# A change to a kernel

A Trainium2 kernel in Tile. Each change is traced through the code before it is run; then its result is given, and at the end why.

## The inputs

From the reference program:

~~~python
D_MODEL = 1024
BATCH = 1
SEQ = 2048
DEPTH = 1
GRID_W = 64
CTX_LEN = 256
MIX_DIM = D_MODEL
ATT_DIM = MIX_DIM // 2
CONV_DIM = MIX_DIM - ATT_DIM
HEAD_DIM = 64
N_HEADS = ATT_DIM // HEAD_DIM
NA_ROWS = 8
NA_COLS = 16
CONV_WIDTH = 31
D_FF = 4 * D_MODEL
IN_PROJ_DIM = 3 * ATT_DIM + 2 * CONV_DIM
N_MOD = 6
ROPE_BASE = 10000.0
EPS = 1e-6
kernel_name = 'hymba_na_conformer_dit_block'
_drawn_inputs = setup_inputs
def setup_inputs(seed: int = 0) -> dict:
    key = jax.random.key(seed)
    ks = jax.random.split(key, 18)
    n = jax.random.normal
    return {
        'x': n(ks[0], (BATCH, SEQ, D_MODEL), jnp.float32),
        'c': n(ks[1], (BATCH, D_MODEL), jnp.float32),
        'ctx': n(ks[2], (BATCH, CTX_LEN, D_MODEL), jnp.float32),
        'c_ctx': n(ks[3], (D_MODEL,), jnp.float32),
        'w_ada': n(ks[4], (DEPTH, D_MODEL, N_MOD * D_MODEL), jnp.float32) * (0.5 * D_MODEL ** -0.5),
        'b_ada': 0.02 * n(ks[5], (DEPTH, N_MOD * D_MODEL), jnp.float32),
        'norm1_g': 1.0 + 0.02 * n(ks[6], (DEPTH, D_MODEL), jnp.float32),
        'norm2_g': 1.0 + 0.02 * n(ks[7], (DEPTH, D_MODEL), jnp.float32),
        'w_in': n(ks[8], (DEPTH, D_MODEL, IN_PROJ_DIM), jnp.float32) * D_MODEL ** -0.5,
        'dw_kernel': n(ks[9], (DEPTH, CONV_WIDTH, CONV_DIM), jnp.float32) * CONV_WIDTH ** -0.5,
        'dw_bias': 0.02 * n(ks[10], (DEPTH, CONV_DIM), jnp.float32),
        'conv_ln_g': 1.0 + 0.02 * n(ks[11], (DEPTH, CONV_DIM), jnp.float32),
        'conv_ln_b': 0.02 * n(ks[12], (DEPTH, CONV_DIM), jnp.float32),
        'rpb': 0.5 * n(ks[13], (DEPTH, N_HEADS, 2 * NA_ROWS - 1, 2 * NA_COLS - 1), jnp.float32),
        'w_out': n(ks[14], (DEPTH, MIX_DIM, D_MODEL), jnp.float32) * MIX_DIM ** -0.5,
        'w_mlp1': n(ks[15], (DEPTH, D_MODEL, D_FF), jnp.float32) * D_MODEL ** -0.5,
        'w_mlp2': n(ks[16], (DEPTH, D_FF, D_MODEL), jnp.float32) * D_FF ** -0.5,
        'final_g': 1.0 + 0.02 * n(ks[17], (D_MODEL,), jnp.float32),
    }
def setup_inputs(seed=0):
    import zlib
    import numpy as np
    out = dict(_drawn_inputs(seed))
    spreads = {}
    factors = {'ctx': 3.104,
     'norm1_g': 8.0,
     'norm2_g': 15.718,
     'dw_bias': 24.769,
     'conv_ln_g': 36.202,
     'conv_ln_b': 39.105,
     'rpb': 7.564,
     'final_g': 22.438}
    for name, (base, spread) in spreads.items():
        noise = np.random.default_rng([zlib.crc32(name.encode()), seed]).standard_normal(out[name].shape)
        drawn = base * np.exp(spread * noise) if base else spread * noise
        out[name] = __import__('jax').numpy.asarray(drawn.astype(out[name].dtype))
    for name, factor in factors.items():
        out[name] = (out[name] * factor).astype(out[name].dtype)
    return out
~~~

## The kernel

This version passes the check below. Parts that the changes do not touch are left out, as marked.

~~~python
from collections import deque
from contextlib import ExitStack
import numpy as np
import concourse.bass as bass
import concourse.tile as tile
from concourse import mybir
from concourse.masks import make_identity
from concourse._compat import with_exitstack
F32 = mybir.dt.float32
F32R = mybir.dt.float32r
BF16 = mybir.dt.bfloat16
AF = mybir.ActivationFunctionType
ALU = mybir.AluOpType
PSUM = bass.MemoryType.PSUM
DRAM = bass.MemoryType.DRAM
P = 128
D = 1024
S = 2048
CTX = 256
ROWS, W = 32, 64
HD = 64
FF = 4096
CW = 31
PAD = CW // 2
NKR, NKC = 8, 16
NEG = -1e30
EPS = 1e-6
KD = D // P
BLK = 1024
NB = S // BLK
@with_exitstack
def hybrid_layer(ctx: ExitStack, tc: tile.TileContext, a: dict, out: bass.AP):
    nc = tc.nc
    TE, VE, SE, GE, SY = nc.tensor, nc.vector, nc.scalar, nc.gpsimd, nc.sync
    const = ctx.enter_context(tc.tile_pool(name="const", bufs=1))
    ring = ctx.enter_context(tc.tile_pool(name="ring", bufs=1))
    ps = ctx.enter_context(tc.tile_pool(name="ps", bufs=1, space=PSUM))
    dr = ctx.enter_context(tc.tile_pool(name="dr", bufs=1, space=DRAM))
    def psA(name):
        return ps.tile([P, 1024], F32, tag="A", bufs=4, name=name)
    def raw(name):
        return ring.tile([P, 1024], F32, tag="R", bufs=4, name=name)
    def wtile(name):
        return ring.tile([P, 1024], F32R, tag="W", bufs=8, name=name)
    def ttile(name):
        return ring.tile([P, 4096], F32R, tag="T", bufs=4, name=name)
    def gtile(shape, dt, name):
        return ring.tile(shape, dt, tag="G", bufs=4, name=name)
    def f(t):
        return t.bitcast(F32)
    def split_w(src_ap, kdim, name, pool_w=wtile):
        r = raw(name + "r")
        rv = r.rearrange("p (k n) -> p k n", k=kdim)
        for d, s in src_ap(rv):
            SY.dma_start(d, s)
        h, l = pool_w(name + "h"), pool_w(name + "l")
        SE.copy(h, r)
        GE.tensor_tensor(l, r, f(h), ALU.subtract)
        return h, l
    def mm3(outp, lh, ll, rh, rl, start, stop):
        TE.matmul(outp, lh, rh, start=start, stop=False)
        TE.matmul(outp, lh, rl, start=False, stop=False)
        TE.matmul(outp, ll, rh, start=False, stop=stop)
    q_d = dr.tile([4, 2, 2, P, S], F32, name="q_d")
    k_d = dr.tile([4, P, S + CTX], F32, name="k_d")
    v_d = dr.tile([S + CTX, 2 * 512], F32, name="v_d")
    at_d = dr.tile([4, P, S], F32, name="at_d")
    cv_d = dr.tile([4, P, S], F32, name="cv_d")
    xn_d = dr.tile([S, D], F32, name="xn_d")
    xm_d = dr.tile([S // 2, D], F32, name="xm_d")
    xc_d = dr.tile([CTX, D], F32, name="xc_d")
    g_d = dr.tile([4, D], F32, name="g_d")
    rp_d = dr.tile([120, 96], F32, name="rp_d")
    ZL = 120 * 96 + 96
    z_d = dr.tile([32 * ZL + 16384], F32, name="z_d")
    tf_d = dr.tile([8, 2, 32, 15 * 40], F32, name="tf_d")
    ti_d = dr.tile([8, 2, 32, 14 * 40], F32, name="ti_d")
    ident = const.tile([P, P], F32, name="ident")
    ones = const.tile([P, P], F32, name="ones")
    ones512 = const.tile([P, P], F32, name="ones512")
    epst = const.tile([P, 1], F32, name="epst")
    NV = 28
    vcol = const.tile([P, NV], F32, name="vcol")
    dwk = const.tile([P, 4, CW], F32, name="dwk")
    sil = const.tile([P, 16], F32, name="sil")
    rst = const.tile([P, 16], F32, name="rst")
    ip = ExitStack()
    pa = ip.enter_context(tc.tile_pool(name="pa", bufs=1))
    def rstd_of(dst, ss, n=D):
        SE.activation(dst, ss, AF.Sqrt, bias=epst, scale=1.0 / n)
        VE.reciprocal(dst, dst)
    vrow = gtile([P, P], F32, "vrow")
    VE.memset(vrow, 0.0)
    def kp(ap):
        return ap.rearrange("(k p) -> k p", p=P)
    rows = [(0, 8, kp(a["c"][0])), (8, 8, kp(a["c_ctx"])), (16, 4, kp(a["dw_bias"][0])),
# ... lines 97 to 114 left out
    silb = pa.tile([P, KD, P], F32, tag="m1", bufs=1, name="silb")
    VE.tensor_copy(silb.rearrange("p k (j n) -> p k j n", j=2),
                   sil.rearrange("p (j k) -> p k j", j=2).unsqueeze(3).broadcast_to([P, KD, 2, 64]))
    silh = pa.tile([P, KD, P], F32R, tag="cos", name="silh")
    sill = pa.tile([P, KD, P], F32R, tag="sin", name="sill")
# ... lines 120 to 122 left out
    def x_tile(name):
        return pa.tile([P, D], F32, tag="x", bufs=4, name=name)
# ... lines 125 to 127 left out
    gb = pa.tile([P, D], F32, tag="H", bufs=4, name="gb")
    dwr = gtile([CW, 512], F32, "dwr")
    SE.dma_start(dwr, a["dw_kernel"][0])
    for hf in (1, 0):
# ... lines 132 to 134 left out
    for kp_ in range(KD // 2):
        wt = ring.tile([P, 2, 2048], F32, tag="T", bufs=4, name=f"wa{kp_}")
# ... lines 137 to 161 left out
    def norm_mod(tiles, A, B, name, sq=None):
        n = len(tiles)
        ss = pa.tile([P, 4], F32, tag="ss", bufs=2, name=name + "ss")
        for i, xt in enumerate(tiles):
            jk = gtile([P, D], BF16, f"{name}j{i}")
            SE.activation(jk, xt, AF.Square, accum_out=ss[:, i:i + 1])
        rstd_of(ss[:, 0:n], ss[:, 0:n])
        def mod(i, eng=GE):
            xt = tiles[i]
            VE.scalar_tensor_tensor(xt, xt, ss[:, i:i + 1], A, ALU.mult, ALU.mult)
            eng.tensor_tensor(xt, xt, B, ALU.add)
        return mod
    def trans(xt, dh, dl, name):
        pt = psA(name)
        for k in range(KD):
            TE.transpose(pt[:, k * P:(k + 1) * P], xt[:, k * P:(k + 1) * P], ident)
        ptv = pt.rearrange("p (k n) -> p k n", k=KD)
        SE.copy(dh, ptv)
        VE.tensor_tensor(dl, ptv, f(dh), ALU.subtract)
    def new_T(name):
        th, tl = ttile(name + "h"), ttile(name + "l")
        return tuple(t.rearrange("p (k n) -> p k n", k=KD) for t in (th, tl))
    Ar = pa.tile([P, D], F32, name="Ar")
    Br = pa.tile([P, D], F32, name="Br")
# ... lines 186 to 196 left out
    Ac = pa.tile([P, D], F32, tag="acc", bufs=2, name="Ac")
    Bc = pa.tile([P, D], F32, tag="acc", bufs=2, name="Bc")
# ... lines 199 to 201 left out
    def bias_tables():
        rp = pa.tile([120, 96], F32, name="rp")
# ... lines 204 to 206 left out
        cm = pa.tile([64, 40], F32, name="cm")
        SY.dma_start(cm, a["colmask"])
        neg = pa.tile([64, 120], F32, name="neg")
# ... lines 210 to 213 left out
        for q in range(8):
            tb = pa.tile([64, 15, 40], F32, tag="cp", bufs=1, name=f"tb{q}")
# ... lines 216 to 225 left out
        for hf in range(2):
# ... lines 227 to 232 left out
        for hf in range(2):
            def src(rv, hf=hf):
                o = 0
                res = []
                for c0, n in segs:
                    res.append((rv[:, :, o:o + n],
                                w_in[hf * 512:(hf + 1) * 512, c0:c0 + n].rearrange("(k p) n -> p k n", p=P)))
                    o += n
                return res
            ws.append(split_w(src, 4, f"{name}_{hf}"))
        def get(k, sl):
            h, l = ws[k // 4]
            kk = k % 4
            return (h.rearrange("p (k n) -> p k n", k=4)[:, kk, sl],
                    l.rearrange("p (k n) -> p k n", k=4)[:, kk, sl])
        return get
    bg, bgp, pe_todo, pe_later = deque(), deque(), [], []
    def pump(nv, npool):
        for q, n in ((bg, nv), (bgp, npool)):
            for _ in range(n):
                if q:
                    q.popleft()()
    halo = pa.tile([P, 4, 2 * PAD], F32, name="halo")
    def conv(b, ct, Ht):
# ... lines 257 to 260 left out
        def first():
            acc = pa.tile([P, 1040], F32, tag="acc", bufs=2, name=f"acc{b}_{ct}")[:, 0:n]
            box["a"] = acc
            if on_pool:
                SE.activation(acc, Ht[:, 0:n], AF.Identity, bias=dwb[:, ct:ct + 1], scale=dwk[:, ct, 0:1])
            else:
                VE.tensor_scalar(acc, Ht[:, 0:n], dwk[:, ct, 0:1], dwb[:, ct:ct + 1], ALU.mult, ALU.add)
        def tap(j):
            acc = box["a"]
            if on_pool:
                pr = pa.tile([P, 1040], F32, tag="cp", bufs=1, name=f"cp{b}_{j}")[:, 0:n]
                SE.activation(pr, Ht[:, j:j + n], AF.Copy, scale=dwk[:, ct, j:j + 1])
                GE.tensor_tensor(acc, acc, pr, ALU.add)
            else:
                VE.scalar_tensor_tensor(acc, Ht[:, j:j + n], dwk[:, ct, j:j + 1], acc, ALU.mult, ALU.add)
            if j == CW - 1:
                SY.dma_start(cv_d[ct][:, t0:t0 + n], acc)
# ... lines 278 to 281 left out
    def ada_chunk(ch):
        box = {}
        def load(k):
            r = raw(f"wr{ch}_{k}")
            SY.dma_start(r, wada[k * P:(k + 1) * P, ch * D:(ch + 1) * D])
            box[k] = r
        def step(k):
            if k == 0:
                box["a"] = pa.tile([P, D], F32, tag="ada", bufs=1, name=f"ada{ch}")
# ... lines 291 to 302 left out
        def finish():
# ... lines 304 to 308 left out
            br = pa.tile([1, D], F32, tag="m1", bufs=1, name=f"br{ch}")
# ... lines 310 to 318 left out
    TH = [T0, None]
    def load_x_half(b, hf):
        tiles = []
        for i in range(4):
            if b == 0 and i < 3:
                xt = pa.tile([P, D], F32, tag="H", bufs=4, name=f"x{b}{hf}{i}")
            elif b == 0:
                xt = pa.tile([P, D], F32, tag="ada", bufs=1, name=f"x{b}{hf}{i}")
# ... lines 327 to 335 left out
    def trans_half(tiles, b, hf):
        T = new_T(f"t{b}{hf}")
        for i, xt in enumerate(tiles):
            sl = slice(i * P, (i + 1) * P)
            trans(xt, T[0][:, :, sl], T[1][:, :, sl], f"tr{b}{hf}{i}")
        TH[hf] = T
# ... lines 342 to 354 left out
    def ctxT(k, sl):
        return cth[k // 4][:, k % 4, sl], cth[2 + k // 4][:, k % 4, sl]
    def rope_store(b, sec, gq, hf, pt):
        nm = f"{b}{sec}{gq}{hf}"
# ... lines 359 to 362 left out
        qs = pa.tile([P, 2, 512], F32, tag="qs", bufs=1, name="qs" + nm)
        sw = gtile([P, 2, 512], F32, "sw" + nm)
        m1 = pa.tile([P, 2, 512], F32, tag="m1", bufs=1, name="m1" + nm)
        SE.activation(qs, ps2, AF.Copy, scale=(HD ** -0.5 if sec == "q" else 1.0))
# ... lines 367 to 377 left out
        for u, src in ((0, qs), (1, m1)):
# ... lines 379 to 385 left out
            for j in range(2):
                for hd in range(2):
                    for z, t in ((0, h), (1, l)):
                        SY.dma_start(
                            q_d[gq * 2 + j, hd, u][z * 64:z * 64 + 64, :].rearrange("p (h n) -> p h n", h=2)[
                                :, :, r0 * 32:r0 * 32 + 256],
                            f(t)[hd * 64:hd * 64 + 64, j])
    def v_tiles(gets, rows_, wget, gv, nm):
        pt = psA("pv" + nm)
        for i, get in enumerate(gets):
# ... lines 396 to 406 left out
    wnext = load_win(groups[0][3], "w0")
    adas = {ch: ada_chunk(ch) for ch in (2, 3, 4, 5)}
    RATE = {"u": (8, 3), "q": (6, 0), "k": (6, 1), "v": (7, 3)}
    NG = len(groups)
    for gi, (b, kind, idx, _) in enumerate(groups):
# ... lines 412 to 416 left out
        if kind == "u" and idx == 0:
            cosT = pa.tile([P, BLK], F32, tag="cos", name=f"cos{b}")
            sinT = pa.tile([P, BLK], F32, tag="sin", name=f"sin{b}")
# ... lines 420 to 422 left out
        if b == NB - 1 and kind == "q":
            xd = pa.tile([P, D], F32, tag="ada", bufs=1, name=f"xd{idx}")
            SY.dma_start(xd, xc_d[idx * P:(idx + 1) * P, :])
        if b == NB - 1 and kind == "v":
            v_tiles([lambda k, t=t: ctxT(k, slice(t * P, (t + 1) * P)) for t in range(2)], [S, S + P],
                    wget, idx, f"c{idx}")
        for hf in range(2):
            thv, tlv = TH[hf] if TH[hf] else (None, None)
            if kind == "u":
                ct = idx
                if hf == 0:
                    Ht = pa.tile([P, 1072], F32, tag="H", bufs=4, name=f"H{b}{ct}")
                    Hts[ct] = Ht
                    if b == 0:
                        GE.memset(Ht[:, 0:PAD], 0.0)
                    else:
                        VE.tensor_copy(Ht[:, 0:2 * PAD], halo[:, ct, :])
                        GE.memset(Ht[:, 2 * PAD + BLK:3 * PAD + BLK], 0.0)
                Ht = Hts[ct]
                o0 = PAD if b == 0 else 2 * PAD
                pt = psA(f"pu{b}{ct}{hf}")
                nq = 2 if gi == 0 and hf == 0 else 1
                for q_ in range(nq):
                    w_ = 512 // nq
                    for jj in (1, 0):
                        for k in range(KD):
                            lh, ll = wget(k, slice(jj * P, (jj + 1) * P))
                            mm3(pt[:, jj * 512 + q_ * w_:jj * 512 + (q_ + 1) * w_], lh, ll,
                                thv[:, k, q_ * w_:(q_ + 1) * w_], tlv[:, k, q_ * w_:(q_ + 1) * w_],
                                k == 0, k == KD - 1)
                sg = gtile([P, 512], F32, f"sg{b}{ct}{hf}")
                SE.activation(sg, pt[:, 512:1024], AF.Sigmoid)
                VE.tensor_tensor(Ht[:, o0 + hf * 512:o0 + (hf + 1) * 512], pt[:, 0:512], sg, ALU.mult)
                if hf == 1:
                    if b == 0:
                        VE.tensor_copy(halo[:, ct, :], Ht[:, PAD + BLK - 2 * PAD:PAD + BLK])
                    conv(b, ct, Ht)
            elif kind in "qk":
                pt = psA(f"p{kind}{b}{idx}{hf}")
                for j in range(2):
# ... lines 463 to 465 left out
                rope_store(b, kind, idx, hf, pt)
            else:
                for t2 in range(2):
                    def getter(tt, thv=thv, tlv=tlv):
                        sl = slice(tt * P, (tt + 1) * P)
                        return lambda k: (thv[:, k, sl], tlv[:, k, sl])
                    row = b * BLK + hf * 512 + t2 * 256
                    v_tiles([getter(2 * t2), getter(2 * t2 + 1)], [row, row + P], wget, idx, f"{b}{idx}{hf}{t2}")
            if gi == 0 and hf == 0:
                trans_half(xt1, 0, 1)
            if kind == "v" and idx == 1 and b + 1 < NB:
                if hf == 0:
                    trans_half(pend.pop("x"), b + 1, 0)
                    pend["x"] = load_x_half(b + 1, 1)
                else:
                    TH[1] = None
            if b > 0 and kind == "u" and idx == 0 and hf == 0:
                trans_half(pend.pop("x"), b, 1)
            if gi == 0 and hf == 1:
                ts_ = []
                for i in range(2):
# ... lines 487 to 490 left out
                for i in range(2):
                    mod(i)
                    SY.dma_start(xc_d[i * P:(i + 1) * P, :], ts_[i])
            if gi == 3 and hf == 0:
                bias_tables()
            todo, pe_todo[:] = list(pe_later), list(pe_todo)
            pe_later[:], pe_todo[:] = list(pe_todo), []
            for fn in todo:
                fn()
            if kind == "v" and idx == 1 and b + 1 < NB:
                pump(0, 0)
            else:
                pump(*RATE[kind])
        if kind == "v" and idx == 0 and b + 1 < NB:
            pend["x"] = load_x_half(b + 1, 0)
        if b == 0 and gi in (1, 3, 5, 7):
            bg.extend(adas[{1: 2, 3: 3, 5: 4, 7: 5}[gi]])
        if b == NB - 1 and kind == "u" and idx == 3:
            cth = [pa.tile([P, 4, 256], F32R, tag="x", bufs=4, name=f"ct{i}") for i in range(4)]
        if b == NB - 1 and kind == "q":
            i = idx
            xt = xd
            pt = psA(f"ctp{i}")
            for k in range(KD):
                TE.transpose(pt[:, k * P:(k + 1) * P], xt[:, k * P:(k + 1) * P], ident)
            for kq in range(2):
                pv_ = pt[:, kq * 512:(kq + 1) * 512].rearrange("p (k n) -> p k n", k=4)
                dh, dl = cth[kq][:, :, i * P:(i + 1) * P], cth[2 + kq][:, :, i * P:(i + 1) * P]
                SE.copy(dh, pv_)
                VE.tensor_tensor(dl, pv_, f(dh), ALU.subtract)
        if b == NB - 1 and kind == "k":
            pt = psA(f"pck{idx}")
            for j in range(2):
                for k in range(KD):
                    lh, ll = wget(k, slice(j * P, (j + 1) * P))
                    ch_, cl_ = ctxT(k, slice(0, 256))
                    mm3(pt[:, j * 512:j * 512 + 256], lh, ll, ch_, cl_, k == 0, k == KD - 1)
            kk_ = gtile([P, 2, 256], F32, f"kc{idx}")
            SE.copy(kk_, pt.rearrange("p (j n) -> p j n", j=2)[:, :, 0:256])
            for j in range(2):
                SY.dma_start(k_d[idx * 2 + j][:, S:S + CTX], kk_[:, j, :])
# ... lines 532 to 540 left out
    wo = {}
    def load_wo(i):
        n, kh = i // 2, i % 2
        def src(rv):
            return [(rv, w_out[kh * 512:(kh + 1) * 512, n * 256:(n + 1) * 256].rearrange("(k p) n -> p k n", p=P))]
        if i < 4:
            wo[i] = split_w(src, 4, f"wo{i}")
        else:
            if i % 2 == 0:
                wo["T", i // 2] = ttile(f"woT{i}")
            t = wo["T", i // 2]
            o = (i % 2) * 2048
            views = [t[:, o:o + 1024], t[:, o + 1024:o + 2048]]
            wo[i] = split_w(src, 4, f"wo{i}", lambda nm: views.pop(0))
    class Mix:
        def __init__(self, u, tiles, pool):
            self.u, self.tiles, self.pool = u, tiles, pool
        def load(self):
            u, pool = self.u, self.pool
            sl = slice(u * 256, (u + 1) * 256)
            self.ar, self.cx, self.sq = raw(f"ar{u}"), raw(f"cx{u}"), raw(f"sq{u}")
            SY.dma_start(self.cx.rearrange("p (k n) -> p k n", k=4), cv_d[:, :, sl].rearrange("k p n -> p k n"))
            SY.dma_start(self.ar.rearrange("p (k n) -> p k n", k=4), at_d[:, :, sl].rearrange("k p n -> p k n"))
            self.sums(self.cx)
        def sums(self, src):
            u, pool = self.u, self.pool
            s2 = pool.tile([P, 512], F32, tag="ms2", bufs=1, name=f"ms2{u}")
            self.s1 = pool.tile([P, 256], F32, tag="ms1", bufs=1, name=f"ms1{u}")
            GE.tensor_tensor(s2, src[:, 0:512], src[:, 512:1024], ALU.add)
            GE.tensor_tensor(self.s1, s2[:, 0:256], s2[:, 256:512], ALU.add)
        def p1(self):
            self.pt = psA(f"mx{self.u}")
            TE.matmul(self.pt[:, 0:256], ones512, self.s1, start=True, stop=True)
            c3 = self.cx.rearrange("p (k n) -> p k n", k=4)
            VE.tensor_tensor(c3, c3, self.pt[:, 0:256].unsqueeze(1).broadcast_to([P, 4, 256]), ALU.subtract)
            SE.activation(self.sq, self.cx, AF.Square)
            self.sums(self.sq)
        def p2(self):
            u, pool = self.u, self.pool
            for t in range(2):
                TE.matmul(self.pt[:, 256 + t:257 + t], self.s1[:, t * P:(t + 1) * P], ones512[:, 0:1],
                          start=True, stop=True)
            rs = pool.tile([P, 2], F32, tag="mrs", bufs=1, name=f"mrs{u}")
            rstd_of(rs, self.pt[:, 256:258], 1)
            self.dg = pool.tile([P, 2, P], F32, tag="mdg", bufs=1, name=f"mdg{u}")
            for t in range(2):
                VE.tensor_scalar(self.dg[:, t, :], ident, rs[:, t:t + 1], None, ALU.mult)
        def p3(self):
            u = self.u
            for t in range(2):
                TE.matmul(self.pt[:, 512 + t * P:512 + (t + 1) * P], ones, self.dg[:, t, :], start=True, stop=True)
            c3 = self.cx.rearrange("p (k n) -> p k n", k=4)
            VE.tensor_tensor(c3, c3, self.pt[:, 512:768].unsqueeze(1).broadcast_to([P, 4, 256]), ALU.mult)
            ah, al, ch, cl = (self.tiles(f"mt{u}{i}") for i in range(4))
            SE.copy(ah, self.ar)
            GE.tensor_tensor(al, self.ar, f(ah), ALU.subtract)
            for k in range(4):
                SE.activation(self.sq[:, k * 256:(k + 1) * 256], self.cx[:, k * 256:(k + 1) * 256],
                              AF.Silu, bias=lnb[:, k:k + 1], scale=lng[:, k:k + 1])
            VE.tensor_copy(ch, self.sq)
            VE.tensor_tensor(cl, self.sq, f(ch), ALU.subtract)
            self.hl = [(ah, al), (ch, cl)]
        def get(self, k, t):
            h, l = self.hl[k // 4]
            o = (k % 4) * 256 + t * P
            return h[:, o:o + P], l[:, o:o + P]
    SC0 = 440
    at = ExitStack()
    ap = at.enter_context(tc.tile_pool(name="ap", bufs=1))
    KT, KC, VC, QT, VT, BT = {}, {}, {}, {}, {}, {}
    def geom(g):
        if g == 0:
            return 0, 8
        if g == 7:
            return 24, 8
        return 4 * g - 4, 11
    def typ(g):
        return 0 if g == 0 else (2 if g == 7 else 1)
    def load_kc(pr):
        vc = ap.tile([P, 2, 2, P], F32R, tag="vc", bufs=2, name=f"vc{pr}")
        SY.dma_start(f(vc), v_d[S:S + CTX, pr * 256:(pr + 1) * 256].rearrange("(c p) (h s) -> p c h s", p=P, h=2))
        VC[pr] = vc
        for hd in range(2):
            r = ap.tile([P, 256], F32, tag="kcr", bufs=1, name=f"kcr{pr}{hd}")
            for dup in range(2):
                SY.dma_start(r[dup * 64:dup * 64 + 64, :], k_d[pr][hd * 64:hd * 64 + 64, S:S + CTX])
            kc = ap.tile([P, 2, 256], F32R, tag="kc", bufs=3, name=f"kc{pr}{hd}")
            VE.tensor_copy(kc[:, 0, :], r)
            GE.tensor_tensor(kc[:, 1, :], r, f(kc)[:, 0, :], ALU.subtract)
            KC[pr, hd] = kc
    def load_k(pr, hd, hf):
        if hf == 0:
            KT[pr, hd] = ttile(f"kt{pr}{hd}")
        kt = KT[pr, hd]
        r = raw(f"kr{pr}{hd}{hf}")
        for dup in range(2):
            SY.dma_start(r[dup * 64:dup * 64 + 64, :],
                         k_d[pr][hd * 64:hd * 64 + 64, hf * 1024:(hf + 1) * 1024])
        hh = kt[:, hf * 1024:(hf + 1) * 1024]
        VE.tensor_copy(hh, r)
        GE.tensor_tensor(kt[:, 2048 + hf * 1024:2048 + (hf + 1) * 1024], r, f(hh), ALU.subtract)
    def load_q(pr, hf, g):
        q = ap.tile([P, 2, 2, P], F32R, tag="q", bufs=3, name=f"q{pr}{hf}{g}")
        t0 = hf * 1024 + g * 128
        SY.dma_start(f(q), q_d[pr, :, :, :, t0:t0 + 128].rearrange("h u p n -> p h u n"))
        QT[pr, hf, g] = q
    def load_v(pr, hf, g):
        r0, nr = geom(g)
        v = ap.tile([P, 4, 2, P], F32R, tag="v", bufs=4, name=f"v{pr}{hf}{g}")
        vv = v_d[0:S, :].rearrange("(r c) n -> r c n", c=W)
        for ch in range((nr + 2) // 3):
            n = min(3, nr - 3 * ch)
            SY.dma_start(f(v)[0:n * 40, ch, :, :],
                         vv[r0 + 3 * ch:r0 + 3 * ch + n, hf * 24:hf * 24 + 40, pr * 256:(pr + 1) * 256])
        VT[pr, hf, g] = v
    def load_b(pr, hf, g, hd):
        ty = typ(g)
        key = (pr, hf, ty, hd)
        if key in BT:
            return
        h = pr * 2 + hd
        bt = ring.tile([P, 1024], F32, tag="W", bufs=8, name=f"bi{pr}{hf}{ty}{hd}")
        GE.memset(bt[:, SC0:696], 0.0)
        _, nr = geom(g)
        nw = nr * 40
        for i in range(4):
            src = (ti_d if ty == 1 else tf_d)[h, hf]
            o = (7 - i if ty == 0 else 3 - i) * 40
            SY.dma_start(bt[i * 32:(i + 1) * 32, SC0 - nw:SC0], src[:, o:o + nw])
        BT[key] = bt
    st_ = {}
    TW = psA("tw")
    TX = psA("tx")
    groups_ = [(pr, hf, g) for pr in range(4) for g in range(8) for hf in range(2)]
    NP = len(groups_)
    def qk(p, hd):
        pr, hf, g = groups_[p]
        r0, nr = geom(g)
        nw = nr * 40
        q, kt, kc = QT[pr, hf, g], KT[pr, hd], KC[pr, hd]
        s = psA(f"s{p}_{hd}")
        for z in range(2):
            win = kt[:, z * 2048:(z + 1) * 2048].rearrange("p (r c) -> p r c", c=W)[
                :, r0:r0 + nr, hf * 24:hf * 24 + 40]
            TE.matmul(s[:, 512 - nw:512], q[:, hd, 1, :], win, start=(z == 0), stop=(z == 1))
        for z in range(2):
            TE.matmul(s[:, 512:768], q[:, hd, 0, :], kc[:, z, :], start=(z == 0), stop=(z == 1))
        c0, nch = SC0 - nw, (nr + 2) // 3
        st_[p, hd] = d = {"c0": c0, "nch": nch, "nr": nr}
        bt = BT[pr, hf, typ(g), hd]
        sb = ap.tile([P, 696], F32, tag="S", bufs=7, name=f"sb{p}_{hd}")
        mx = ap.tile([P, 1], F32, tag="mx", bufs=4, name=f"mx{p}_{hd}")
        VE.tensor_tensor_reduce(sb[:, c0:696], s[:, 512 - nw:768], bt[:, c0:696], 1.0, -3e38,
                                ALU.add, ALU.max, mx)
        nm = ap.tile([P, 1], F32, tag="nm", bufs=4, name=f"nm{p}_{hd}")
        VE.tensor_scalar(nm, mx, -1.0, None, ALU.mult)
        sm = ap.tile([P, 1], F32, tag="sm", bufs=4, name=f"sm{p}_{hd}")
        pb = sb
        SE.activation(pb[:, c0:696], sb[:, c0:696], AF.Exp, bias=nm, accum_out=sm)
        d["pb"], d["sm"] = pb, sm
    def norm(p, hd):
        d = st_[p, hd]
        c0, pb = d["c0"], d["pb"]
        ri = ap.tile([P, 1], F32, tag="ri", bufs=4, name=f"ri{p}_{hd}")
        VE.reciprocal(ri, d["sm"])
        GE.tensor_scalar(pb[:, c0:696], pb[:, c0:696], ri, 1.0, ALU.mult, ALU.mult)
    def tr_win(p, hd):
        d = st_[p, hd]
        c0, nch, pb = d["c0"], d["nch"], d["pb"]
        t = TW[:, hd * 512:(hd + 1) * 512]
        for ch in range(nch):
            TE.transpose(t[0:120, ch * P:(ch + 1) * P], pb[:, c0 + 120 * ch:c0 + 120 * ch + 120], ident)
        pw = gtile([P, 4, 2, P], F32R, f"pw{p}_{hd}")
        tv = t[0:120, 0:nch * P].rearrange("p (c n) -> p c n", c=nch)
        SE.copy(pw[0:120, 0:nch, 0, :], tv)
        VE.tensor_tensor(pw[0:120, 0:nch, 1, :], tv, f(pw)[0:120, 0:nch, 0, :], ALU.subtract)
        d["pw"] = pw
    def tr_ctx(p):
        t = TX[:, 0:512]
        for hd in range(2):
            pb = st_[p, hd]["pb"]
            for ch in range(2):
                o = (2 * hd + ch) * P
                TE.transpose(t[:, o:o + P], pb[:, SC0 + P * ch:SC0 + P * ch + P], ident)
        pc = ap.tile([P, 4, 2, P], F32R, tag="pc", bufs=2, name=f"pc{p}")
        tv = t.rearrange("p (c n) -> p c n", c=4)
        SE.copy(pc[:, :, 0, :], tv)
        VE.tensor_tensor(pc[:, :, 1, :], tv, f(pc)[:, :, 0, :], ALU.subtract)
        st_[p, "pc"] = pc
    def pvm(p, hd):
        pr, hf, g = groups_[p]
        d = st_.pop((p, hd))
        nch, nr, pw, pc = d["nch"], d["nr"], d["pw"], st_[p, "pc"]
        v, vc = VT[pr, hf, g], VC[pr]
        o = TX[:, 512 + hd * 256:768 + hd * 256]
        for ch in range(nch):
            n = 40 * min(3, nr - 3 * ch)
            TE.matmul(o, v[0:n, ch, hd, :], pw[0:n, ch, :, :], start=(ch == 0), stop=False)
        for ch in range(2):
            TE.matmul(o, vc[:, ch, hd, :], pc[:, 2 * hd + ch, :, :], start=False, stop=(ch == 1))
    def fold(p):
        pr, hf, g = groups_[p]
        st_.pop((p, "pc"))
        ob = ap.tile([P, 2, 256], F32, tag="ob", bufs=1, name=f"ob{p}")
        SE.copy(ob, TX[:, 512:1024].rearrange("p (j n) -> p j n", j=2))
        t1 = ap.tile([P, 2, P], F32, tag="t1", bufs=1, name=f"t1{p}")
        t2 = ap.tile([64, 2, P], F32, tag="t2", bufs=1, name=f"t2{p}")
        if hf == 0:
            st_["ao"] = ap.tile([64, 2, 4, W], F32, tag="ao", bufs=2, name=f"ao{p}")
        ao = st_["ao"]
        GE.tensor_tensor(t1, ob[:, :, 0:P], ob[:, :, P:2 * P], ALU.add)
        GE.tensor_scalar(t2, t1[64:128], 1.0, 1.0, ALU.mult, ALU.mult)
        for h in range(2):
            GE.tensor_tensor(ao[:, h, :, hf * 32:hf * 32 + 32], t1[0:64, h].rearrange("p (r c) -> p r c", c=32),
                             t2[:, h].rearrange("p (r c) -> p r c", c=32), ALU.add)
        if hf == 1:
            st_["store"] = (at_d[pr].rearrange("(h d) n -> d h n", h=2)[:, :, g * 256:(g + 1) * 256],
                            ao.rearrange("p h r c -> p h (r c)"))
    def loads(p):
        if p + 3 < NP:
            for hd in range(2):
                load_b(*groups_[p + 3], hd)
        if p + 2 < NP:
            load_q(*groups_[p + 2])
        if p + 1 < NP:
            load_v(*groups_[p + 1])
        pr, within = p // 16, p % 16
        if pr < 3 and 8 <= within < 12:
            load_k(pr + 1, within % 2, (within - 8) // 2)
        if pr < 3 and within == 13:
            load_kc(pr + 1)
        if pr == 3 and within in (2, 4, 6, 8):
            load_wo(within // 2 + 3)
    load_kc(0)
    for hf in range(2):
        for hd in range(2):
            load_k(0, hd, hf)
    for p in range(2):
        load_q(*groups_[p])
        for hd in range(2):
            load_b(*groups_[p], hd)
    load_b(*groups_[2], 0)
    load_b(*groups_[2], 1)
    load_v(*groups_[0])
    mix0 = Mix(0, lambda nm: gtile([P, 1024], F32R, nm), ap)
    for p in range(NP + 2):
        if "store" in st_:
            SY.dma_start(*st_.pop("store"))
        if p < NP:
            loads(p)
            qk(p, 0)
        if p == NP - 1:
            mix0.load()
        if 0 <= p - 1 < NP:
            norm(p - 1, 1)
            tr_win(p - 1, 0)
        if 0 <= p - 2 < NP:
            pvm(p - 2, 0)
        if p == NP:
            load_wo(0)
            load_wo(1)
            mix0.p1()
        if p < NP:
            qk(p, 1)
            norm(p, 0)
        if 0 <= p - 1 < NP:
            tr_win(p - 1, 1)
            tr_ctx(p - 1)
        if p == NP + 1:
            mix0.p2()
        if 0 <= p - 2 < NP:
            pvm(p - 2, 1)
            fold(p - 2)
    mix0.p3()
    if "store" in st_:
        SY.dma_start(*st_.pop("store"))
    load_wo(2)
    load_wo(3)
    at.close()
    T2 = {}
    with tc.tile_pool(name="po", bufs=1) as po:
        rows_ = []
        for i, nm in ((0, "g1"), (2, "A2"), (3, "B2")):
            r = po.tile([P, D], F32, name=nm)
            SY.dma_start(r, g_d[i].partition_broadcast(P))
            rows_.append(r)
        g1, A2, B2 = rows_
        def later(t, xw):
            if t < 4:
                if t == 0:
                    T2[0, 0] = new_T("h20")
                sl = slice(t * P, (t + 1) * P)
                trans(xw, T2[0, 0][0][:, :, sl], T2[0, 0][1][:, :, sl], f"th{t}")
            elif t >= 8:
                SY.dma_start(xm_d[(t - 8) * P:(t - 7) * P, :], xw)
        prev = None
        keep = []
        mix = mix0
        for t in range(16):
            u, th_ = t // 2, t % 2
            if th_ == 0 and u < 7:
                if u % 2 == 0:
                    nmix = Mix(u + 1, lambda nm: po.tile([P, 1024], F32R, tag="mt", bufs=4, name=nm), po)
                else:
                    nmix = Mix(u + 1, lambda nm: gtile([P, 1024], F32R, nm), po)
                nmix.load()
            xt = po.tile([P, D], F32, tag="xo", bufs=2, name=f"xo{t}")
            SY.dma_start(xt, xin[t * P:(t + 1) * P, :])
            pp = psA(f"po{t}")
            for n in range(4):
                for k in range(KD):
# ... lines 852 to 854 left out
                    mm3(pp[:, n * 256:(n + 1) * 256], lh, ll,
                        wh[:, kk * 256:(kk + 1) * 256], wl[:, kk * 256:(kk + 1) * 256], k == 0, k == KD - 1)
                if u < 7 and th_ == 0 and n in (1, 2, 3):
                    (None, nmix.p1, None, nmix.p2)[n] and (None, nmix.p1, None, nmix.p2)[n]()
                if u < 7 and th_ == 1 and n == 1:
                    nmix.p3()
            if th_ == 1:
                mix = nmix
            if prev is not None:
                later(t - 1, prev)
            tm = po.tile([P, D], F32, tag="tm", bufs=1, name=f"tm{t}")
            VE.tensor_tensor(tm, pp, g1, ALU.mult)
            GE.tensor_tensor(xt, tm, xt, ALU.add)
            SY.dma_start(xn_d[t * P:(t + 1) * P, :], xt)
            if 4 <= t < 8:
                xw = po.tile([P, D], F32, tag="xk", bufs=4, name=f"xk{t}")
                keep.append(xw)
            else:
                xw = po.tile([P, D], F32, tag="xw", bufs=2, name=f"xw{t}")
            SE.activation(xw, xt, AF.Square, accum_out=rst[:, t:t + 1])
            rstd_of(rst[:, t:t + 1], rst[:, t:t + 1])
            VE.scalar_tensor_tensor(xw, xt, rst[:, t:t + 1], A2, ALU.mult, ALU.mult)
            GE.tensor_tensor(xw, xw, B2, ALU.add)
            prev = xw
        later(15, prev)
# ... lines 880 to 883 left out
    with tc.tile_pool(name="mp", bufs=1) as mp:
        g2 = mp.tile([P, D], F32, name="g2")
        SY.dma_start(g2, g_d[1].partition_broadcast(P))
        fg = mp.tile([P, D], F32, name="fg")
        SY.dma_start(fg, a["final_g"].partition_broadcast(P))
        NC = FF // 256
        def load_w1(c):
            ws = []
            for kh in range(2):
                def src(rv, kh=kh):
                    return [(rv, w1[kh * 512:(kh + 1) * 512, c * 256:(c + 1) * 256].rearrange(
                        "(k p) n -> p k n", p=P))]
                ws.append(split_w(src, 4, f"w1_{c}{kh}"))
            return ws
        def load_w2(c):
            ws = []
            for kh in range(2):
                def src(rv, kh=kh):
                    return [(rv[:, 0, :], w2[c * 256 + kh * P:c * 256 + (kh + 1) * P, :])]
                ws.append(split_w(src, 1, f"w2_{c}{kh}"))
            return ws
        def trans_next(b, hf):
            T2[b, hf] = new_T(f"h2{b}{hf}")
            for i in range(4):
                t = hf * 4 + i
                xt = mp.tile([P, D], F32, tag="xm", bufs=4, name=f"xm{t}")
                SY.dma_start(xt, xm_d[t * P:(t + 1) * P, :])
                sl = slice(i * P, (i + 1) * P)
                trans(xt, T2[b, hf][0][:, :, sl], T2[b, hf][1][:, :, sl], f"tm{t}")
        def hidden(b, c, hf, w1s):
            thv, tlv = T2[b, hf]
            pp = psA(f"ph{b}{c}{hf}")
            hh, hl = gtile([P, 2, 512], F32R, f"hh{b}{c}{hf}"), gtile([P, 2, 512], F32R, f"hl{b}{c}{hf}")
            for fc in range(2):
                pf = pp[:, fc * 512:(fc + 1) * 512]
                for k in range(KD):
                    wh, wl = w1s[k // 4]
                    o = (k % 4) * 256 + fc * P
                    mm3(pf, wh[:, o:o + P], wl[:, o:o + P], thv[:, k, :], tlv[:, k, :], k == 0, k == KD - 1)
                nm = f"{b}{c}{hf}{fc}"
                rl = mp.tile([P, 512], F32, tag="rl", bufs=2, name="rl" + nm)
                SE.activation(rl, pf, AF.Relu)
                sq = mp.tile([P, 512], F32, tag="sq", bufs=2, name="sq" + nm)
                VE.scalar_tensor_tensor(sq, pf, 0.0, rl, ALU.max, ALU.mult)
                SE.copy(hh[:, fc, :], sq)
                VE.tensor_tensor(hl[:, fc, :], sq, f(hh)[:, fc, :], ALU.subtract)
            return hh, hl
        w1n = load_w1(0)
        for b in range(NB):
            accs, xfs = [], []
            for c in range(NC):
# ... lines 935 to 940 left out
                for tt in range(8):
# ... lines 942 to 950 left out
                    if c == 0:
                        accs.append(mp.tile([P, D], F32, tag="ac", bufs=8, name=f"ac{b}{tt}"))
                        VE.tensor_copy(accs[tt], po_)
                    elif not last:
                        VE.tensor_tensor(accs[tt], po_, accs[tt], ALU.add)
                    ac = accs[tt]
                    if c == NC - 2:
                        xt = mp.tile([P, D], F32, tag="xm", bufs=4, name=f"xf{t}")
                        SY.dma_start(xt, xn_d[t * P:(t + 1) * P, :])
                        VE.tensor_tensor(ac, ac, g2, ALU.mult)
                        GE.tensor_tensor(ac, xt, ac, ALU.add)
                    if last:
                        y = mp.tile([P, D], F32, tag="y", bufs=2, name=f"y{t}")
                        VE.tensor_tensor(y, po_, g2, ALU.mult)
                        GE.tensor_tensor(ac, y, ac, ALU.add)
                        ss = mp.tile([P, 1], F32, tag="ssf", bufs=2, name=f"ssf{t}")
                        SE.activation(y, ac, AF.Square, accum_out=ss)
                        rstd_of(ss, ss)
                        VE.scalar_tensor_tensor(ac, ac, ss, fg, ALU.mult, ALU.mult)
                        SY.dma_start(out[t * P:(t + 1) * P, :], ac)
                    if last and b + 1 < NB and tt == 1:
                        trans_next(b + 1, 0)
                    if last and b + 1 < NB and tt == 5:
                        trans_next(b + 1, 1)
_INS = ['x', 'c', 'ctx', 'c_ctx', 'w_ada', 'b_ada', 'norm1_g', 'norm2_g', 'w_in', 'dw_kernel', 'dw_bias',
        'conv_ln_g', 'conv_ln_b', 'rpb', 'w_out', 'w_mlp1', 'w_mlp2', 'final_g']
def _shape_constants():
# ... lines 978 to 981 left out
    for p in range(P):
        d = p % HD
        ang = ((row if d < 32 else col) * inv[d % 16]).astype(np.float32)
        cos[p] = np.cos(ang)
        sin[p] = np.sin(ang) * (-1.0 if d % 32 < 16 else 1.0)
    cm = np.full((64, 40), NEG, np.float32)
    for c in range(64):
# ... lines 989 to 992 left out
def kernel(**inputs):
# ... lines 994 to 996 left out
    from concourse.bass_utils import run_bass_kernel_spmd as _run
    nc = _bacc.Bacc("TRN2", target_bir_lowering=False, num_devices=1)
    arrays, args = {}, {}
    named = {n: np.ascontiguousarray(inputs[n]) for n in _INS}
    named.update(_shape_constants())
    for name, arr in named.items():
        arrays[f"in_{name}"] = arr
        args[name] = nc.dram_tensor(f"in_{name}", arr.shape, _mybir.dt.from_np(arr.dtype), kind="ExternalInput").ap()
    out = nc.dram_tensor("out_0", (1, S, D), F32, kind="ExternalOutput").ap()
    with _tile.TileContext(nc, schedule_with_timeline_sim=True) as tc:
        hybrid_layer(tc, args, out[0])
    r = _run(nc, [arrays], core_ids=[0])
    return r.results[0]["out_0"]
~~~

## The check

Each version is built for the chip and then run in the instruction-level simulator with its race detector on. The run must end, and the outputs must be finite and agree with the reference within bounds. A version can fail by a data race, a semaphore race, a deadlock, NaN or inf, wrong values, a read of memory that it has not written, or a refusal by the build. The simulator fills memory that was never written with NaN and refuses most reads of bytes that still belong to an earlier tile. Tile gives a tile its slot at its first write; tiles of one tag take their slots in the order in which the code first writes them, while other ready work may be reordered; a deadlock over slots is found when the kernel is built.

## Change 1, to the kernel above

~~~diff
--- before.py
+++ after.py
@@ -685,48 +685,60 @@
             TE.matmul(s[:, 512 - nw:512], q[:, hd, 1, :], win, start=(z == 0), stop=(z == 1))
         for z in range(2):
             TE.matmul(s[:, 512:768], q[:, hd, 0, :], kc[:, z, :], start=(z == 0), stop=(z == 1))
-        c0, nch = SC0 - nw, (nr + 2) // 3
-        st_[p, hd] = d = {"c0": c0, "nch": nch, "nr": nr}
+        st_[p, hd] = {"s": s, "c0": SC0 - nw, "nw": nw, "nch": (nr + 2) // 3, "nr": nr}
+    def addmax(p, hd):
+        pr, hf, g = groups_[p]
+        d = st_[p, hd]
+        c0, nw = d["c0"], d["nw"]
         bt = BT[pr, hf, typ(g), hd]
         sb = ap.tile([P, 696], F32, tag="S", bufs=7, name=f"sb{p}_{hd}")
         mx = ap.tile([P, 1], F32, tag="mx", bufs=4, name=f"mx{p}_{hd}")
-        VE.tensor_tensor_reduce(sb[:, c0:696], s[:, 512 - nw:768], bt[:, c0:696], 1.0, -3e38,
+        VE.tensor_tensor_reduce(sb[:, c0:696], d["s"][:, 512 - nw:768], bt[:, c0:696], 1.0, -3e38,
                                 ALU.add, ALU.max, mx)
         nm = ap.tile([P, 1], F32, tag="nm", bufs=4, name=f"nm{p}_{hd}")
         VE.tensor_scalar(nm, mx, -1.0, None, ALU.mult)
-        sm = ap.tile([P, 1], F32, tag="sm", bufs=4, name=f"sm{p}_{hd}")
-        pb = sb
-        SE.activation(pb[:, c0:696], sb[:, c0:696], AF.Exp, bias=nm, accum_out=sm)
-        d["pb"], d["sm"] = pb, sm
+        d["pb"], d["nm"] = sb, nm
+    def expo(p, hd):
+        d = st_[p, hd]
+        c0, pb = d["c0"], d["pb"]
+        d["sm"] = ap.tile([P, 1], F32, tag="sm", bufs=4, name=f"sm{p}_{hd}")
+        SE.activation(pb[:, c0:696], pb[:, c0:696], AF.Exp, bias=d["nm"], accum_out=d["sm"])
+    def recip(p, hd):
+        d = st_[p, hd]
+        d["ri"] = ap.tile([P, 1], F32, tag="ri", bufs=4, name=f"ri{p}_{hd}")
+        VE.reciprocal(d["ri"], d["sm"])
     def norm(p, hd):
         d = st_[p, hd]
         c0, pb = d["c0"], d["pb"]
-        ri = ap.tile([P, 1], F32, tag="ri", bufs=4, name=f"ri{p}_{hd}")
-        VE.reciprocal(ri, d["sm"])
-        GE.tensor_scalar(pb[:, c0:696], pb[:, c0:696], ri, 1.0, ALU.mult, ALU.mult)
+        GE.tensor_scalar(pb[:, c0:696], pb[:, c0:696], d["ri"], 1.0, ALU.mult, ALU.mult)
     def tr_win(p, hd):
         d = st_[p, hd]
         c0, nch, pb = d["c0"], d["nch"], d["pb"]
         t = TW[:, hd * 512:(hd + 1) * 512]
         for ch in range(nch):
             TE.transpose(t[0:120, ch * P:(ch + 1) * P], pb[:, c0 + 120 * ch:c0 + 120 * ch + 120], ident)
-        pw = gtile([P, 4, 2, P], F32R, f"pw{p}_{hd}")
-        tv = t[0:120, 0:nch * P].rearrange("p (c n) -> p c n", c=nch)
-        SE.copy(pw[0:120, 0:nch, 0, :], tv)
-        VE.tensor_tensor(pw[0:120, 0:nch, 1, :], tv, f(pw)[0:120, 0:nch, 0, :], ALU.subtract)
-        d["pw"] = pw
+    def win_h(p, hd):
+        d = st_[p, hd]
+        nch = d["nch"]
+        d["pw"] = gtile([P, 4, 2, P], F32R, f"pw{p}_{hd}")
+        d["tv"] = TW[0:120, hd * 512:hd * 512 + nch * P].rearrange("p (c n) -> p c n", c=nch)
+        SE.copy(d["pw"][0:120, 0:nch, 0, :], d["tv"])
+    def win_l(p, hd):
+        d = st_[p, hd]
+        pw, nch = d["pw"], d["nch"]
+        VE.tensor_tensor(pw[0:120, 0:nch, 1, :], d["tv"], f(pw)[0:120, 0:nch, 0, :], ALU.subtract)
+    TC = TX[:, 0:512].rearrange("p (c n) -> p c n", c=4)
     def tr_ctx(p):
-        t = TX[:, 0:512]
         for hd in range(2):
             pb = st_[p, hd]["pb"]
             for ch in range(2):
-                o = (2 * hd + ch) * P
-                TE.transpose(t[:, o:o + P], pb[:, SC0 + P * ch:SC0 + P * ch + P], ident)
-        pc = ap.tile([P, 4, 2, P], F32R, tag="pc", bufs=2, name=f"pc{p}")
-        tv = t.rearrange("p (c n) -> p c n", c=4)
-        SE.copy(pc[:, :, 0, :], tv)
-        VE.tensor_tensor(pc[:, :, 1, :], tv, f(pc)[:, :, 0, :], ALU.subtract)
-        st_[p, "pc"] = pc
+                TE.transpose(TC[:, 2 * hd + ch, :], pb[:, SC0 + P * ch:SC0 + P * ch + P], ident)
+    def ctx_h(p):
+        st_[p, "pc"] = pc = ap.tile([P, 4, 2, P], F32R, tag="pc", bufs=2, name=f"pc{p}")
+        SE.copy(pc[:, :, 0, :], TC)
+    def ctx_l(p):
+        pc = st_[p, "pc"]
+        VE.tensor_tensor(pc[:, :, 1, :], TC, f(pc)[:, :, 0, :], ALU.subtract)
     def pvm(p, hd):
         pr, hf, g = groups_[p]
         d = st_.pop((p, hd))
@@ -738,24 +750,55 @@
             TE.matmul(o, v[0:n, ch, hd, :], pw[0:n, ch, :, :], start=(ch == 0), stop=False)
         for ch in range(2):
             TE.matmul(o, vc[:, ch, hd, :], pc[:, 2 * hd + ch, :, :], start=False, stop=(ch == 1))
-    def fold(p):
+    def out_b(p):
+        st_.pop((p, "pc"))
+        st_[p, "ob"] = ob = ap.tile([P, 2, 256], F32, tag="ob", bufs=1, name=f"ob{p}")
+        SE.copy(ob, TX[:, 512:1024].rearrange("p (j n) -> p j n", j=2))
+    def fold1(p):
+        ob = st_.pop((p, "ob"))
+        st_[p, "t1"] = t1 = ap.tile([P, 2, P], F32, tag="t1", bufs=1, name=f"t1{p}")
+        GE.tensor_tensor(t1, ob[:, :, 0:P], ob[:, :, P:2 * P], ALU.add)
+    def fold2(p):
+        st_[p, "t2"] = t2 = ap.tile([64, 2, P], F32, tag="t2", bufs=1, name=f"t2{p}")
+        GE.tensor_scalar(t2, st_[p, "t1"][64:128], 1.0, 1.0, ALU.mult, ALU.mult)
+    def fold3(p):
         pr, hf, g = groups_[p]
-        st_.pop((p, "pc"))
-        ob = ap.tile([P, 2, 256], F32, tag="ob", bufs=1, name=f"ob{p}")
-        SE.copy(ob, TX[:, 512:1024].rearrange("p (j n) -> p j n", j=2))
-        t1 = ap.tile([P, 2, P], F32, tag="t1", bufs=1, name=f"t1{p}")
-        t2 = ap.tile([64, 2, P], F32, tag="t2", bufs=1, name=f"t2{p}")
+        t1, t2 = st_.pop((p, "t1")), st_.pop((p, "t2"))
         if hf == 0:
             st_["ao"] = ap.tile([64, 2, 4, W], F32, tag="ao", bufs=2, name=f"ao{p}")
         ao = st_["ao"]
-        GE.tensor_tensor(t1, ob[:, :, 0:P], ob[:, :, P:2 * P], ALU.add)
-        GE.tensor_scalar(t2, t1[64:128], 1.0, 1.0, ALU.mult, ALU.mult)
         for h in range(2):
             GE.tensor_tensor(ao[:, h, :, hf * 32:hf * 32 + 32], t1[0:64, h].rearrange("p (r c) -> p r c", c=32),
                              t2[:, h].rearrange("p (r c) -> p r c", c=32), ALU.add)
         if hf == 1:
-            st_["store"] = (at_d[pr].rearrange("(h d) n -> d h n", h=2)[:, :, g * 256:(g + 1) * 256],
-                            ao.rearrange("p h r c -> p h (r c)"))
+            SY.dma_start(at_d[pr].rearrange("(h d) n -> d h n", h=2)[:, :, g * 256:(g + 1) * 256],
+                         ao.rearrange("p h r c -> p h (r c)"))
+    OPS = {"C": ctx_h, "c": ctx_l, "X": tr_ctx, "B": out_b, "f1": fold1, "f2": fold2, "f3": fold3}
+    for h_ in range(2):
+        for nm_, fn_ in (("Q", qk), ("A", addmax), ("E", expo), ("R", recip), ("N", norm), ("W", tr_win),
+                         ("H", win_h), ("L", win_l), ("V", pvm)):
+            OPS[f"{nm_}{h_}"] = lambda p, fn_=fn_, h_=h_: fn_(p, h_)
+    CYCLE = (
+        (TE, (("Q0", 0), ("Q1", 0), ("W0", 1), ("V0", 2), ("X", 1), ("W1", 1), ("V1", 2))),
+        (VE, (("A0", 0), ("L1", 2), ("A1", 0), ("R0", 0), ("L0", 1), ("c", 1), ("R1", 0))),
+        (SE, (("H1", 2), ("H0", 1), ("E0", 0), ("C", 1), ("E1", 0), ("B", 2))),
+        (GE, (("f1", 3), ("N0", 0), ("f2", 3), ("N1", 0), ("f3", 3))),
+    )
+    NEED = {"X": [("N0", 0), ("N1", 0), ("c", 1)], "C": [("X", 0), ("V0", 2), ("V1", 2)], "c": [("C", 0)],
+            "B": [("V0", 0), ("V1", 0), ("f1", 1)], "f1": [("B", 0), ("f3", 1)], "f2": [("f1", 0), ("f3", 1)],
+            "f3": [("f2", 0)]}
+    for h_ in "01":
+        NEED.update({"Q" + h_: [("A" + h_, 1)], "A" + h_: [("Q" + h_, 0), ("X", 3), ("W0", 3), ("W1", 3)],
+                     "E" + h_: [("A" + h_, 0)], "R" + h_: [("E" + h_, 0), ("N" + h_, 1)],
+                     "N" + h_: [("R" + h_, 0)],
+                     "W" + h_: [("N" + h_, 0), ("L" + h_, 1)], "H" + h_: [("W" + h_, 0), ("V" + h_, 2)],
+                     "L" + h_: [("H" + h_, 0)], "V" + h_: [("L" + h_, 0), ("c", 0), ("B", 1)]})
+    def last_of(eng, start):
+        ins = nc.cur_bb.bb.instructions
+        for i in range(len(ins) - 1, start - 1, -1):
+            if ins[i].engine == eng.engine:
+                return ins[i]
+        return None
     def loads(p):
         if p + 3 < NP:
             for hd in range(2):
@@ -783,37 +826,40 @@
     load_b(*groups_[2], 1)
     load_v(*groups_[0])
     mix0 = Mix(0, lambda nm: gtile([P, 1024], F32R, nm), ap)
-    for p in range(NP + 2):
-        if "store" in st_:
-            SY.dma_start(*st_.pop("store"))
-        if p < NP:
+    done, tails = set(), {}
+    def emit(eng, op, p):
+        n0 = len(nc.cur_bb.bb.instructions)
+        if op == "Q0":
             loads(p)
-            qk(p, 0)
-        if p == NP - 1:
-            mix0.load()
-        if 0 <= p - 1 < NP:
-            norm(p - 1, 1)
-            tr_win(p - 1, 0)
-        if 0 <= p - 2 < NP:
-            pvm(p - 2, 0)
-        if p == NP:
-            load_wo(0)
-            load_wo(1)
-            mix0.p1()
-        if p < NP:
-            qk(p, 1)
-            norm(p, 0)
-        if 0 <= p - 1 < NP:
-            tr_win(p - 1, 1)
-            tr_ctx(p - 1)
-        if p == NP + 1:
-            mix0.p2()
-        if 0 <= p - 2 < NP:
-            pvm(p - 2, 1)
-            fold(p - 2)
+            n0 = len(nc.cur_bb.bb.instructions)
+            if p == NP - 1:
+                mix0.load()
+                n0 = len(nc.cur_bb.bb.instructions)
+        if eng in tails:
+            with tc.issue_after(tails[eng]):
+                OPS[op](p)
+        else:
+            OPS[op](p)
+        tails[eng] = last_of(eng, n0)
+        done.add((op, p))
+    seqs = [(eng, deque((op, it - sh) for it in range(NP + 4) for op, sh in ops if 0 <= it - sh < NP))
+            for eng, ops in CYCLE]
+    while any(q for _, q in seqs):
+        moved = False
+        for eng, q in seqs:
+            while q:
+                op, p = q[0]
+                if any(p >= dd and (o, p - dd) not in done for o, dd in NEED[op]):
+                    break
+                q.popleft()
+                emit(eng, op, p)
+                moved = True
+        assert moved, [q[0] for _, q in seqs if q]
+    load_wo(0)
+    load_wo(1)
+    mix0.p1()
+    mix0.p2()
     mix0.p3()
-    if "store" in st_:
-        SY.dma_start(*st_.pop("store"))
     load_wo(2)
     load_wo(3)
     at.close()
~~~

### Trace

1. Hunks in order.
- `qk` keeps only the matmuls into a tag "A" tile `s`; `addmax` takes `sb` (tag "S", 7), `mx`, `nm` (4 each); `expo` takes `sm` (4); `recip` takes `ri` (4); `norm` keeps the GE scale.
- `tr_win` is split into transposes into TW, `win_h` (SE, tag "G" 4) and `win_l` (VE). `tr_ctx` is split the same way over `TC`, a view of TX bank 0, with `pc` (2).
- `fold` becomes `out_b` (`ob`, 1), `fold1` (`t1`, 1), `fold2` (`t2`, 1), `fold3` (`ao`, 2, with the SY store moved inside).
- `CYCLE`, `NEED`, `last_of`: a fixed per-engine order, the emission conditions, a search for the last instruction.
- The `for p in range(NP + 2)` loop becomes `emit` under `tc.issue_after`; `load_wo(0)`, `load_wo(1)`, `mix0.p1/p2` move after it.

2. Does the emission loop reach its end, or does `assert moved` fire? At it=0 TE emits Q0(0), Q1(0), then stops at Q0(1), which needs A0(0). VE emits A0(0), A1(0) and stops at R0(0); SE emits E0(0), E1(0); GE waits for R0(0). Next round VE emits R0(0), R1(0), as TE has first issued Q0(1), Q1(1) and stopped at W0(0). GE then emits N0(0), N1(0), and W0(0), X(0), W1(0) follow. The start moves.

3. A middle trip, it=20. TE: Q0(20), Q1(20) need A(19). W0(19) needs N0(19), L0(18). V0(18) needs L0(18), c(18), B(17), all from trip 19. X(19) needs N(19), c(18). W1(19) and V1(18) need L1(18), which sits in VE's trip 20 after A0(20), and H1(18) in SE's trip 20 needs only W1(18), V1(16). A0(20) needs Q0(20), already passed. C(19) needs X(19), and R1(20) sits behind c(19), so no edge returns. B(18) needs V1(18) and f1(17); f1(17) needs B(17), f3(16). Each edge points to an earlier trip or an earlier place in this one.

4. Last trips: `range(NP + 4)` gives it up to 67; f3 at shift 3 reaches p=63 at it=66, and `0 <= it - sh < NP` drops p=64. All queues empty.

5. "A" slots: TW and TX hold two, the `s` tiles two. `"Q" + h_: [("A" + h_, 1)]` puts the reader of the `s` two tiles back ahead of each new one. TW is first written by W0(0), now after four `s` tiles: Q0(0), Q1(0), Q0(1), Q1(1) could fill all four slots. A0(0) and A1(0) precede, so two slots come free for TW and TX. No circular wait.

6. "S": sb(p,0) is tile 2p and displaces 2p-7, that is (p-4,1); sb(p,1) displaces (p-3,0). A waits for X, W0, W1 of p-3, the last readers. That closes it.

7. Small tags at p=10. `nm`(10,0) displaces (8,0), read by E0(8); R1(9), which needs E1(9), precedes A0(10) on VE. `sm`(10,0) displaces the one R0(8) read, earlier on VE. `ri`(10,0) displaces the one N0(8) read; R0(10) demands N0(9). `pc`(10) displaces pc(8): C demands V0(8), V1(8). `ob`: B demands f1(9). `t1`, `t2`: f1 and f2 demand f3(9). `ao`: two back, its store is already written in `fold3`.

8. "G": first writes go H0(0), H1(0), H0(1), H1(1), since SE lists H1(it-2) before H0(it-1). H0(2) demands V0(0), H1(2) demands V1(0). Four slots suffice.

9. Loads sit at Q0(p). q(p+2) displaces q(p-1): Q1(p-1) is earlier on TE. v(p+1) displaces v(p-3): V1(p-3) is in TE trip p-1. Both close.

10. Bias tiles, tag "W", 8 slots. At p=13 `load_b` for group 16 displaces the type 1, hf 0 pair, last read by A0(12) and A1(12). Q0(13) demands only A0(12); can A1(12) come later? V1(10) precedes Q0(13) and needs L1(10); VE emits A0(12), L1(10), and its greedy `while q` goes straight on to A1(12), whose Q1(12) exists. So A1(12) is earlier. Group 17 at p=14 against A1(13), and group 19 at p=16 against A1(15), come out alike.

11. `kc` has three slots. At p=13 kc(1,1) displaces kc(0,0), still read by Q0(14), Q0(15), later in the code. Its VE copy must be held back. Do the new edges trap it? `loads(p)` is outside `issue_after`, and `n0` is retaken after it, so this copy never becomes a tail. Nothing chained before Q1(16) reads kc(1,1); Q0(14), Q0(15) proceed, then the slot frees. At p=29 and 45 the same. No cycle.

12. "T": woT4 at p=50 displaces kt(2,0), read last at p=47; woT6 displaces kt(2,1). Closed.

13. Python state. `pvm` pops (p,hd), but W, X, H, L of p precede V through `NEED`; `st_[p,"pc"]` is popped by `out_b` after both V. `fold3` pops `t1`, `t2` after f2. `st_["ao"]` is set at even p and used at p+1, in order on GE. All names exist before use.

14. PSUM. V0 and V1 share TX bank 1; the Trainium skill's PSUM page says a `first_mm` clears a whole bank's bits, so overlapping groups would lose sums. V0's last matmul is the tail before X, X before W1, W1 before V1, so V0's group has closed when V1 begins. Clearing bits leaves V0's data. V0(p+1) demands B(p), the reader. The X transposes and the C, c reads use bank 0 and Tile orders them by tile accesses.

15. Operands: GE's ops in `CYCLE` touch only `pb`, `ri`, `ob`, `t1`, `t2`, `ao`, all in SBUF; PSUM readers are SE and VE. `win_l` and `ctx_l` take one PSUM input and one SBUF input, within the same page's one-PSUM-input limit for VectorE. `addmax` likewise reads `s` beside SBUF `bt`. The 120-row `tv` covers only columns written by `tr_win`. `TC[:, 2 * hd + ch, :]` is the same 128 columns as before.

16. Tails: each op ends with at least one instruction on its own engine after `n0`, so `last_of` should find one; f3's SY store is skipped by the engine test. The edges run from later to earlier traced work, acyclic. Whether `nc.cur_bb.bb.instructions` and the engine-keyed dictionary behave as used depends on the builder, which the printed lines do not show.

17. The tail after the loop. `mix0.load()` at p=63 reads at_d columns 0:256; pr 3's store is in f3(49), long emitted. `load_wo(0/1)` reuse "W" slots of read bias tiles; `p1` takes an "A" slot after A(62) or A(63); `p3` takes four "G" slots whose V(62), V(63) readers are emitted. `sq` gets an "R" slot once a weight staging tile is split. `ap` tags and sizes are the same.

18. Weighing: no fault stands. The riskiest new access is the slot reuse at `loads(p)`, the bias tile against A1(p-1); VE's order with L1 before A1, and V1(p-3)'s need of L1, close it. The remaining doubt is the bookkeeping of `issue_after`. The forecast is a pass.

Verdict before the run: it passes the check (chance of passing: 85 in 100).

### Result

The version passed the check.

## Why change 1 passed

A near version produced NaN or inf:

~~~text
NonfiniteError: at_d_69 has 32768 nan elements, 25%
~~~

From that version to this one:

~~~diff
--- before.py
+++ after.py
@@ -772,6 +772,6 @@
                              t2[:, h].rearrange("p (r c) -> p r c", c=32), ALU.add)
         if hf == 1:
-            st_["store"] = (at_d[pr].rearrange("(h d) n -> d h n", h=2)[:, :, g * 256:(g + 1) * 256],
-                            ao.rearrange("p h r c -> p h (r c)"))
+            SY.dma_start(at_d[pr].rearrange("(h d) n -> d h n", h=2)[:, :, g * 256:(g + 1) * 256],
+                         ao.rearrange("p h r c -> p h (r c)"))
     OPS = {"C": ctx_h, "c": ctx_l, "X": tr_ctx, "B": out_b, "f1": fold1, "f2": fold2, "f3": fold3}
     for h_ in range(2):
@@ -831,6 +831,4 @@
         n0 = len(nc.cur_bb.bb.instructions)
         if op == "Q0":
-            if "store" in st_:
-                SY.dma_start(*st_.pop("store"))
             loads(p)
             n0 = len(nc.cur_bb.bb.instructions)
@@ -863,6 +861,4 @@
     mix0.p2()
     mix0.p3()
-    if "store" in st_:
-        SY.dma_start(*st_.pop("store"))
     load_wo(2)
     load_wo(3)
~~~

The place that could most easily break is the at_d write-back, since the new loop emits stages of several p's interleaved. The code decides it: `st_` is a Python dict with a single "store" entry, so a deferred store that is not popped before the next assignment is lost at build time and no DMA is emitted for it.

The near version popped it only when `op == "Q0"`, and once after `mix0.p3()`. In `CYCLE`, `("V1", 2)` puts V1(61) after Q0(63), the last Q0, on TE. B(61) needs V1(61), then f1, f2 and f3 follow, so f3(61) sets the entry after the final pop in the loop. f3(59) does too: GE lists it after N1(62), which needs R1(62), E1(62) and, before that on SE, C(61), while TE runs on from X(61) to Q0(63) in one turn, before SE emits C(61). f3(61) then overwrites f3(59)'s entry and f3(63) overwrites f3(61)'s, and the closing pop emits only p=63's store.

One store covers 128 × 256 = 32768 elements. A `Mix.load` read of at_d covers 4 × 128 × 256 = 131072, and 32768 is 25% of that, as the message prints. The message does not name the columns; likely they are pr 3, g 5, read by `Mix(5)`, the first read to meet a lost store.

In this version `fold3` issues `SY.dma_start(at_d[pr]...` itself at every odd p, so all 32 stores exist, and each is traced before the later `Mix` reads. `last_of` skips it as an SY instruction.

The trace in hindsight. The forecast was right. The reasons were only partly those that matter. Step 1 notes "with the SY store moved inside", and step 7 uses it for the `ao` slot, but no step asks what a deferred store would lose. Step 17 checks at_d only for `mix0` and f3(49), not for the last three, f3(59), f3(61) and f3(63). Step 18 ranks the bias-tile reuse as riskiest; the near version's run points to the at_d store instead.

Step 16 left the `issue_after` and `nc.cur_bb.bb.instructions` bookkeeping open as unknown builder behaviour; the pass settles that they build and run here. It also settles the slot circularity asked about in steps 5 and 11 for this build. Nothing is settled for a chip (not run).

To carry over. When a software-pipelined loop is re-ordered stage by stage, check every single-entry Python handoff for a second assignment before its pop, above all in the drain after the popping stage's last trip.
